# Hybrid attention and state-space layer with normalised output projection and MLP

A Trainium2 kernel in Tile, and a series of changes to it. Each change is traced through the code, then its result is given.

The kernel runs one layer in phases: `prep_ssm` builds discretised state-space tables, `phase_u` projects the inputs, `phase_att` runs windowed attention beside the state scan, `phase_out` joins the two branches, and `phase_mlp` applies the feed-forward part. Most fp32 products go through `split` and `mm3`, which form a high and a low part of each operand and add three matmuls in PSUM. PSUM banks come from the tags `mm` with 6 slots and `bg` with 2 slots, and SBUF tiles rotate through small per-tag slot counts. The code is written under `tc.manual_schedule()`, so each engine's order is the written order. Waits between engines come from the tracked accesses to each tile, and a slot is reused once its earlier tile's accesses are done.

## The inputs

The reference program's inputs, by name, type and shape:

~~~text
x_prompt: float32 [1, 2048, 1024]
x_sample: float32 [8, 4, 1024]
cache_k_win: float32 [1, 8, 128, 2, 64]
cache_v_win: float32 [1, 8, 128, 2, 64]
state_ssm_re: float32 [1, 8, 32, 64]
state_ssm_im: float32 [1, 8, 32, 64]
meta_tokens: float32 [16, 1024]
norm_mix_pre: float32 [1, 1024]
w_in: float32 [1, 1024, 1280]
attn_sinks: float32 [1, 8]
ssm_a_re: float32 [1, 32, 64]
ssm_a_im: float32 [1, 32, 64]
ssm_log_dt: float32 [1, 32]
ssm_b_re: float32 [1, 32, 64, 16]
ssm_b_im: float32 [1, 32, 64, 16]
ssm_c_re: float32 [1, 32, 16, 64]
ssm_c_im: float32 [1, 32, 16, 64]
ssm_d: float32 [1, 32, 16]
w_glu: float32 [1, 512, 512]
norm_att_out: float32 [1, 512]
norm_ssm_out: float32 [1, 512]
w_out: float32 [1, 1024, 1024]
norm_mix_post: float32 [1, 1024]
norm_mlp_pre: float32 [1, 1024]
w_up: float32 [1, 1024, 4096]
w_down: float32 [1, 4096, 1024]
norm_mlp_post: float32 [1, 1024]
~~~

## The kernel

This version passes the check below. Parts that the changes do not touch are left out, as marked.

~~~python
import math
from contextlib import ExitStack
import concourse.bass as bass
import concourse.tile as tile
from concourse import mybir
from concourse._compat import with_exitstack
import concourse._compat as _compat
def _warn_once_fixed(msg, *args, **kwargs):
    kwargs.pop("level", None)
    pass
_compat.warn_once_per_call_stack = _warn_once_fixed
_compat.log.warn_once_per_call_stack = _warn_once_fixed
try:
    import concourse.bass as _b
    _b.log.warn_once_per_call_stack = _warn_once_fixed
except Exception:
    pass
F32 = mybir.dt.float32
F32R = mybir.dt.float32r
AF = mybir.ActivationFunctionType
OP = mybir.AluOpType
AX = mybir.AxisListType
PSUM = bass.MemoryType.PSUM
DRAM = bass.MemoryType.DRAM
D = 1024
NT = 16
NX = 48
NS = 32
NH = 8
FF = 4096
NF = FF // 128
G = 32
NPR = 16
L8 = 8
NC = 276
NCP = 258
NCY = 268
BLK = 264
EPS = 1e-6
NEG = -1e30
MAGIC = 12582912.0
TWO_PI = 2.0 * math.pi
# ... lines 43 to 45 left out
E32 = 2.7182817459106445
EREST = (math.e - E32) / E32
GK = math.sqrt(2.0 / math.pi)
def ap(t, offset, dims):
    return bass.AP(tensor=t.tensor, offset=t.offset + offset, ap=[list(x) for x in dims])
@with_exitstack
def hymba_step(ctx: ExitStack, tc: tile.TileContext, A, O):
    nc = tc.nc
    PE, ACT, DVE, POOL, SP = nc.tensor, nc.scalar, nc.vector, nc.gpsimd, nc.sync
    dram = ctx.enter_context(tc.tile_pool(name="dram", bufs=1, space=DRAM))
    cst = ctx.enter_context(tc.tile_pool(name="cst", bufs=1))
    ps = ctx.enter_context(tc.tile_pool(name="ps", bufs=1, space=PSUM))
    ctx.enter_context(tc.manual_schedule())
    def pool(stack, name, bufs=1):
        return stack.enter_context(tc.tile_pool(name=name, bufs=bufs, reuse_waits="tile"))
    def mm_bank():
        return ps.tile([128, 512], F32, tag="mm", name="mm", bufs=6)
    def bg_bank():
        return ps.tile([128, 512], F32, tag="bg", name="bg", bufs=2)
    def r(t):
        return t.bitcast(F32)
    def split(hi, lo, src, scale=None):
        if scale is None:
            ACT.activation(hi, src, AF.Copy)
            DVE.tensor_tensor(lo, src, r(hi), op=OP.subtract)
        else:
            ACT.activation(hi, src, AF.Copy, scale=scale)
            DVE.scalar_tensor_tensor(lo, src, scale, r(hi), op0=OP.mult, op1=OP.subtract)
    def mm3(out, lhs, rhs, start, stop):
        (ah, al), (bh, bl) = lhs, rhs
        PE.matmul(out, ah, bh, start=start, stop=False)
        PE.matmul(out, ah, bl, start=False, stop=False)
        PE.matmul(out, al, bh, start=False, stop=stop)
    UD = dram.tile([512, L8, NC], F32, name="UD")
    YD = dram.tile([512, L8, NCY], F32, name="YD")
    KD = dram.tile([4, 32, 4 * 240], F32, name="KD")
    BD = dram.tile([NPR, 128, 512], F32, name="BD")
    ED = dram.tile([NPR, 128, 2 * NCP], F32, name="ED")
    ATD = dram.tile([NT, 128, 512], F32, name="ATD")
    H1D = dram.tile([NT * 128 + NS, D], F32, name="H1D")
    HTD = dram.tile([D, NT * 128 + NS], F32, name="HTD")
    ident = cst.tile([128, 128], F32, name="ident")
    SP.dma_start(ident, A["ident"])
    gmix = cst.tile([128, 8], F32, name="gmix")
    SP.dma_start(gmix, A["g_mix"])
    gcat = cst.tile([128, 8], F32, name="gcat")
    gmlp = cst.tile([128, 8], F32, name="gmlp")
    nhalf = cst.tile([128, 32], F32, name="nhalf")
    POOL.memset(nhalf, -0.5)
    ones = cst.tile([128, 2], F32, name="ones")
    POOL.memset(ones, 1.0)
    rstd = cst.tile([128, NT + 1], F32, name="rstd")
    POOL.memset(rstd, 0.0)
    rq = cst.tile([128, NT + 1], F32, name="rq")
    negsink = cst.tile([128, NH], F32, name="negsink")
    sinkS = cst.tile([128, 2], F32, name="sinkS")
    a4 = cst.tile([128, 2, NPR], F32, name="a4")
    r8 = cst.tile([128, NPR], F32, name="r8")
    fin = cst.tile([128, 2, NPR], F32, name="fin")
    h0 = cst.tile([128, 2, NPR, 8], F32, name="h0")
    fins = cst.tile([128, 2, NPR, 8], F32, name="fins")
    qTs = cst.tile([64, 2, NH, NS], F32R, name="qTs")
    kTs = cst.tile([64, 2, 2, NS], F32R, name="kTs")
    vns = cst.tile([NX, 2, 128], F32R, name="vns")
    attS = cst.tile([128, 4, NS], F32, name="attS")
    def pow_rstd(out, ss, tmp, n, p=128):
        DVE.tensor_scalar(tmp, ss, 1.0 / n, EPS, op0=OP.mult, op1=OP.add)
        POOL.tensor_tensor(out, tmp, nhalf[:p, :tmp.shape[-1]], op=OP.pow)
    def w_rows(ap_, k, c0, n):
        return ap_[k * 128:(k + 1) * 128, c0:c0 + n]
    def prep_ssm(pp):
        def t(shape, name, tag=None, bufs=1):
            return pp.tile(shape, F32, name=name, tag=tag or name, bufs=bufs)
        are, aim, ldt = (t([128, NPR], n) for n in ("are", "aim", "ldt"))
        SP.dma_start(are, A["a_re"])
        SP.dma_start(aim, A["a_im"])
        for j in range(2):
            SP.dma_start(ldt[64 * j:64 * j + 64], ap(A["log_dt"], j, [[0, 64], [2, NPR]]))
        bc = t([128, 4, NPR, 16], "bc")
        for n, m in enumerate(("b_re", "b_im", "c_re", "c_im")):
            SP.dma_start(bc[:, n], A[m])
        dsk = t([32, NPR], "dsk")
# ... lines 128 to 131 left out
        SP.dma_start(h0[:, 1], A["s_im"])
        nidx = t([128, 9, NPR], "nidx")
        POOL.iota(nidx, pattern=[[-1, 9], [0, NPR]], base=8, channel_multiplier=0,
                  allow_small_or_imprecise_dtypes=True)
        cidx = t([128, NCP], "cidx")
        POOL.iota(cidx, pattern=[[1, NCP]], base=1, channel_multiplier=0,
                  allow_small_or_imprecise_dtypes=True)
        yield
        ebase = t([128, NPR], "ebase")
        POOL.memset(ebase, E32)
        def exp(out, x, tmp):
            POOL.tensor_tensor(out, ebase, x, op=OP.pow)
            DVE.scalar_tensor_tensor(tmp, x, EREST, out, op0=OP.mult, op1=OP.mult)
            DVE.tensor_tensor(out, out, tmp, op=OP.add)
        sm = [t([128, NPR], f"sm{i}") for i in range(10)]
        dt, ardt, aidt, kk, rr, f1, f8, mag, x0, x1 = sm
        exp(dt, ldt, x0)
        DVE.tensor_tensor(ardt, are, dt, op=OP.mult)
        DVE.tensor_tensor(aidt, aim, dt, op=OP.mult)
        DVE.tensor_scalar(kk, aidt, 1.0 / TWO_PI, MAGIC, op0=OP.mult, op1=OP.add)
        DVE.tensor_scalar(kk, kk, MAGIC, None, op0=OP.subtract)
        DVE.scalar_tensor_tensor(rr, kk, -C1, aidt, op0=OP.mult, op1=OP.add)
        DVE.scalar_tensor_tensor(rr, kk, -C2, rr, op0=OP.mult, op1=OP.add)
        DVE.scalar_tensor_tensor(rr, kk, -C3, rr, op0=OP.mult, op1=OP.add)
        DVE.tensor_scalar(f1, rr, 1.0 / TWO_PI, None, op0=OP.mult)
        mg = t([128, 9, NPR], "mg")
        exp(mg[:, 7], ardt, x0)
        DVE.memset(mg[:, 8], 1.0)
        DVE.tensor_tensor(mg[:, 6], mg[:, 7], mg[:, 7], op=OP.mult)
        DVE.tensor_tensor(mg[:, 5], mg[:, 6], mg[:, 7], op=OP.mult)
        DVE.tensor_tensor(mg[:, 4], mg[:, 6], mg[:, 6], op=OP.mult)
        DVE.tensor_tensor(mg[:, 0:4], mg[:, 4:8], mg[:, 4, None, :].to_broadcast([128, 4, NPR]), op=OP.mult)
        DVE.tensor_copy(r8, mg[:, 0])
        yield
        def wrap(eng, out, u, tmp, shift):
            if shift:
                eng.tensor_scalar(tmp, u, shift, MAGIC, op0=OP.add, op1=OP.add)
                eng.tensor_scalar(tmp, tmp, MAGIC, shift, op0=OP.subtract, op1=OP.subtract)
            else:
                eng.tensor_scalar(tmp, u, MAGIC, MAGIC, op0=OP.add, op1=OP.subtract)
            eng.tensor_tensor(out, u, tmp, op=OP.subtract)
        f1h = pp.tile([128, NPR], F32R, name="f1h")
        f1l = t([128, NPR], "f1l")
# ... lines 175 to 177 left out
        cs9 = t([128, 2, 9, NPR], "cs9")
        bh = r(f1h)[:, None, :].to_broadcast([128, 9, NPR])
        bl = f1l[:, None, :].to_broadcast([128, 9, NPR])
        DVE.tensor_tensor(u9, nidx, bh, op=OP.mult)
        wrap(DVE, u9, u9, k9, 0.0)
        DVE.tensor_tensor(k9, nidx, bl, op=OP.mult)
        DVE.tensor_tensor(u9, u9, k9, op=OP.add)
        wrap(DVE, cs9[:, 1], u9, k9, 0.0)
# ... lines 186 to 188 left out
        for n in range(2):
            DVE.tensor_tensor(pd[:, n], cs9[:, n], mg, op=OP.mult)
        DVE.tensor_copy(a4, pd[:, :, 4, :])
        yield
        pr1, pi1 = pd[:, 0, 7, :], pd[:, 1, 7, :]
        nr, den, cr, ci = (t([128, NPR], n) for n in ("nr", "den", "cr", "ci"))
        DVE.tensor_scalar(nr, pr1, 1.0, None, op0=OP.subtract)
        DVE.tensor_tensor(x0, are, are, op=OP.mult)
        DVE.tensor_tensor(x1, aim, aim, op=OP.mult)
        DVE.tensor_tensor(den, x0, x1, op=OP.add)
        DVE.reciprocal(den, den)
        DVE.tensor_tensor(x0, nr, are, op=OP.mult)
        DVE.tensor_tensor(x1, pi1, aim, op=OP.mult)
        DVE.tensor_tensor(x0, x0, x1, op=OP.add)
        DVE.tensor_tensor(cr, x0, den, op=OP.mult)
        DVE.tensor_tensor(x0, pi1, are, op=OP.mult)
        DVE.tensor_tensor(x1, nr, aim, op=OP.mult)
        DVE.tensor_tensor(x0, x0, x1, op=OP.subtract)
        DVE.tensor_tensor(ci, x0, den, op=OP.mult)
        bb = t([128, 2, NPR, 16], "bb")
        t16 = t([128, NPR, 16], "t16")
        crb = cr[:, :, None].to_broadcast([128, NPR, 16])
        cib = ci[:, :, None].to_broadcast([128, NPR, 16])
        DVE.tensor_tensor(bb[:, 0], bc[:, 0], crb, op=OP.mult)
        DVE.tensor_tensor(t16, bc[:, 1], cib, op=OP.mult)
# ... lines 214 to 217 left out
        bd = t([128, 2, NPR, 32], "bd")
        POOL.memset(bd, 0.0)
        for j in range(2):
            DVE.tensor_copy(bd[64 * j:64 * j + 64, :, :, 16 * j:16 * j + 16],
                            bb[64 * j:64 * j + 64])
        ddg = t([32, NPR, 16], "ddg")
        DVE.tensor_tensor(ddg, dsk[:, :, None].to_broadcast([32, NPR, 16]),
                          eye2[:, None, :].to_broadcast([32, NPR, 16]), op=OP.mult)
        kts = [t([32, 4, 240], f"kt{i}") for i in range(2)]
        for kt in kts:
            POOL.memset(kt, 0.0)
        f8h = pp.tile([128, NPR], F32R, name="f8h")
        f8l = t([128, NPR], "f8l")
        DVE.tensor_scalar(f8, f1, 8.0, None, op0=OP.mult)
        wrap(DVE, f8, f8, x0, 0.0)
        DVE.tensor_copy(f8h, f8)
        DVE.tensor_tensor(f8l, f8, r(f8h), op=OP.subtract)
        yield
        def etab(pr):
            ev = t([128, 2, NCP], "ev", bufs=2)
            u, k = t([128, NCP], "eu"), t([128, NCP], "ek")
            h, l = r(f8h)[:, pr:pr + 1], f8l[:, pr:pr + 1]
            POOL.tensor_scalar(u, cidx, h, None, op0=OP.mult)
            wrap(POOL, u, u, k, 0.0)
            POOL.tensor_scalar(k, cidx, l, None, op0=OP.mult)
            POOL.tensor_tensor(u, u, k, op=OP.add)
            wrap(POOL, ev[:, 1], u, k, 0.0)
            wrap(POOL, ev[:, 0], u, k, 0.25)
            ACT.activation(ev, ev, AF.Sin, scale=6.283185)
            SP.dma_start(ED[pr], ev.rearrange("p a c -> p (a c)"))
# ... lines 248 to 305 left out
    def advance(gen, n=1):
        for _ in range(n):
            next(gen, None)
    def phase_u():
        with ExitStack() as es:
# ... lines 311 to 313 left out
            wh = [pw.tile([128, 512], F32R, name=f"uwh{k}") for k in range(8)]
            wl = [pw.tile([128, 512], F32R, name=f"uwl{k}") for k in range(8)]
            U = pw.tile([128, 4, L8, NC], F32, name="U")
            rr = pw.tile([128, NT * 128 + NX], F32, name="rr")
            ss = pw.tile([128, NT + 1], F32, name="ss")
            sst = pw.tile([128, NT + 1], F32, name="sst")
            xts = {}
            def load_x(b):
                n = BLK if b < 7 else 248
                xr = px.tile([128, 8, BLK], F32, name="xr", tag="xr", bufs=2)
                src = A["xT"][:, b * BLK:b * BLK + n].rearrange("(k p) t -> p k t", p=128)
                step = 1 if b == 0 else 4
                for k in range(0, 8, step):
                    if b == 0:
                        wr = pw.tile([128, 512], F32, name="wr", tag="wr", bufs=3)
# ... lines 329 to 335 left out
            def xsplit(b, xr, n, k, step):
                if b not in xhl:
                    xhl[b] = (px.tile([128, 8, BLK], F32R, name="xh", tag="xh", bufs=2),
                              px.tile([128, 8, BLK], F32R, name="xl", tag="xl", bufs=2))
                xh, xl = xhl[b]
                split(xh[:, k:k + step, :n], xl[:, k:k + step, :n], xr[:, k:k + step, :n])
            def stat(i):
                xt = px.tile([128, D], F32, name="xtok", tag="xtok", bufs=3)
                p = 128 if i < NT else NX
                SP.dma_start(xt[:p], A["x_prompt"][i * 128:(i + 1) * 128] if i < NT else A["x_extra"])
                ACT.activation(xt[:p], xt[:p], AF.Square, accum_out=ss[:p, i:i + 1])
# ... lines 347 to 422 left out
    def phase_att():
        with ExitStack() as es:
# ... lines 425 to 427 left out
            masks = pw.tile([128, 3, 256], F32, name="masks")
            cs = pw.tile([128, NT + 1, 2, 16], F32, name="cs")
# ... lines 430 to 435 left out
            kTr = [pw.tile([128, 2, 4, 128], F32R, name=f"kT{n}") for n in range(2)]
            vr = [pw.tile([128, 4, 2, 192], F32R, name=f"v{n}") for n in range(2)]
# ... lines 438 to 440 left out
            qh = [pw.tile([128, 768], F32R, name=f"qwh{k}") for k in range(8)]
            ql = [pw.tile([128, 768], F32R, name=f"qwl{k}") for k in range(8)]
            X = {}
            def load_x(i):
                n = 128 if i < NT else NX
                xr = wk.tile([128, 8, 128], F32, name="axr", tag="axr", bufs=2)
                src = A["xT"][:, 16 + 128 * i:144 + 128 * i] if i < NT else A["xT_extra"]
                SP.dma_start(xr[:, :, :n], src.rearrange("(k p) t -> p k t", p=128))
                X[i] = [xr, n]
            def split_x(i):
                xr, n = X[i]
                xh = wk.tile([128, 8, 128], F32R, name="axh", tag="axh", bufs=2)
                xl = wk.tile([128, 8, 128], F32R, name="axl", tag="axl", bufs=2)
                split(xh[:, :, :n], xl[:, :, :n], xr[:, :, :n])
                X[i] = (xh, xl, n)
            QK, QT = {}, {}
            def qkv(i):
# ... lines 458 to 464 left out
                t = wk.tile([128, 10, 64], F32, name="qk", tag="qk", bufs=2)
# ... lines 466 to 471 left out
                vh, vl = (vr[m][:n, s, :, 64:128] for m in range(2))
                ACT.activation(vh, vp, AF.Copy, scale=rstd[:n, i:i + 1])
                DVE.scalar_tensor_tensor(vl, vp, rstd[:n, i:i + 1], r(vh), op0=OP.mult, op1=OP.subtract)
                if i >= NT - 1:
                    v = wk.tile([128, 128], F32, name="vraw")
                    ACT.activation(v[:n], pkv[:n, 128:256], AF.Copy, scale=rstd[:n, i:i + 1])
                    if i < NT:
                        SP.dma_start(O["v_p"], v)
# ... lines 480 to 483 left out
            def rope(i):
                t = QK[i]
                n = X[i][2]
                c = cs[:n, i, 0, None, :].to_broadcast([n, 10, 16])
                sn = cs[:n, i, 1, None, :].to_broadcast([n, 10, 16])
                a = wk.tile([128, 10, 16], F32, name="ra", tag="ra", bufs=2)
                b = wk.tile([128, 10, 16], F32, name="rb", tag="rb", bufs=2)
# ... lines 491 to 498 left out
                kd = wk.tile([128, 2, 2, 64], F32, name="kd", tag="kd", bufs=2)
                DVE.tensor_copy(kd[:n], t[:n, 8:10, None, :].to_broadcast([n, 2, 2, 64]))
                QK[i] = (t, kd)
            def tr(i):
                t, kd = QK[i]
                n = X[i][2]
                s = (i if i < NT else 3) % 4
                pk = mm_bank()
                for kv in range(2):
                    PE.transpose(pk[:, 128 * kv:128 * kv + n], kd[:n, kv].rearrange("p a d -> p (a d)"),
                                 ident[:n, :n])
                src = pk[:, :256].rearrange("p (k t) -> p k t", k=2)[:, :, :n]
                split(kTr[0][:, :, s, :n], kTr[1][:, :, s, :n], src)
                if i < NT:
                    pq = mm_bank()
                    for hp in range(4):
                        PE.transpose(pq[:, 128 * hp:128 * hp + 128],
                                     t[:, 2 * hp:2 * hp + 2].rearrange("p h d -> p (h d)"), ident)
                    h = wk.tile([128, 512], F32R, name="qTh", tag="qTh", bufs=2)
                    l = wk.tile([128, 512], F32R, name="qTl", tag="qTl", bufs=2)
# ... lines 519 to 521 left out
                for n2 in range(2):
                    DVE.tensor_copy(kTs[:, n2], kTr[n2].bitcast(F32)[:64, :, s, :NS])
                pq = mm_bank()
                for h in range(NH):
                    PE.transpose(pq[:64, n * h:n * h + n], t[:n, h, :], ident[:n, :n])
                src = pq[:64, :n * NH].rearrange("p (h t) -> p h t", h=NH)[:, :, :NS]
                split(qTs[:, 0], qTs[:, 1], src)
            def slots(i):
                c, p = i % 4, (i - 1) % 4
                return (p, c) if p < c else (c, p)
            SM = {}
            def scores(i):
# ... lines 534 to 536 left out
                e = wk.tile([128, NH, 256], F32, name="e", tag="e", bufs=2)
                mx = wk.tile([128, 4, NH], F32, name="mx", tag="mx", bufs=2)
                for kv in range(2):
                    pts = [mm_bank(), mm_bank()]
                    for u in range(2):
                        hp = 2 * kv + u
                        ops = []
                        for j in range(2):
                            sl = slice(64 * j, 64 * j + 64)
                            kk = [kTr[n][sl, kv, a:b + 1:b - a, :] for n in range(2)]
                            qq = [x[sl, 128 * hp:128 * hp + 128] for x in (h, l)]
                            ops.append((pts[j][:, 256 * u:256 * u + 256], qq, kk))
                        for x, (qi, ki) in enumerate(((0, 0), (0, 1), (1, 0))):
                            for o_, qq, kk in ops:
                                PE.matmul(o_, qq[qi], kk[ki], start=(x == 0), stop=(x == 2))
                    for j in range(2):
                        for u in range(2):
                            hd = 4 * kv + 2 * u + j
                            DVE.tensor_tensor_reduce(e[:, hd], pts[j][:, 256 * u:256 * u + 256], masks[:, m], 1.0,
                                                     -3e38, op0=OP.add, op1=OP.max,
                                                     accum_out=mx[:, 0, hd:hd + 1])
                SM[i] = (e, mx)
            def softmax(i):
                e, mx = SM[i]
                DVE.scalar_tensor_tensor(mx[:, 1], mx[:, 0], -1.0, negsink, op0=OP.mult, op1=OP.min)
                DVE.tensor_tensor(mx[:, 2], mx[:, 1], negsink, op=OP.subtract)
                for h in range(NH):
                    ACT.activation(e[:, h], e[:, h], AF.Exp, bias=mx[:, 1, h:h + 1],
                                   accum_out=mx[:, 3, h:h + 1])
                ACT.activation(mx[:, 2], mx[:, 2], AF.Exp)
            def normal(i):
                e, mx = SM[i]
                DVE.tensor_tensor(mx[:, 3], mx[:, 3], mx[:, 2], op=OP.add)
                DVE.reciprocal(mx[:, 3], mx[:, 3])
                for h in range(NH):
                    DVE.tensor_scalar(e[:, h], e[:, h], mx[:, 3, h:h + 1], None, op0=OP.mult)
            PT = {}
            def ptrans(i, kv):
                e, _ = SM[i]
                for kb in range(2):
                    pt = mm_bank()
                    for pos in range(4):
                        h = 4 * kv + 2 * (pos % 2) + pos // 2
                        PE.transpose(pt[:, 128 * pos:128 * pos + 128], e[:, h, 128 * kb:128 * kb + 128], ident)
                    h_ = wk.tile([128, 512], F32R, name="PTh", tag="PTh", bufs=3)
                    l_ = wk.tile([128, 512], F32R, name="PTl", tag="PTl", bufs=3)
                    split(h_, l_, pt)
                    PT[i, kv, kb] = (h_, l_)
            PO = {}
            def pv(i, kv):
                if kv == 0:
                    PO[i] = mm_bank()
                po = PO[i]
                sl = slots(i)
                n = 0
                for kb in range(2):
                    for par in range(2):
                        c0 = 64 if par == 0 else 0
                        vv = [vr[m][:, sl[kb], kv, c0:c0 + 128] for m in range(2)]
                        pp = [x[:, 256 * par:256 * par + 256] for x in PT[i, kv, kb]]
                        mm3(po[:, 256 * kv:256 * kv + 256], vv, pp, n == 0, n == 3)
                        n += 1
                if kv == 1:
                    at = wk.tile([128, 512], F32, name="at", tag="at", bufs=2)
                    ACT.activation(at, po, AF.Copy)
                    SP.dma_start(ATD[i], at)
            SX, SS, SH = {}, {}, {}
            wz = [sp.tile([128, 2, 2, 192], F32R, name=f"wz{n}") for n in range(2)]
            for n in range(2):
                POOL.memset(wz[n].bitcast(F32), 0.0)
            def s_load(pr):
                x = sp.tile([128, 2, NC], F32, name="sx", tag="sx", bufs=2)
                bt = sp.tile([128, 4, 128], F32, name="sb", tag="sb", bufs=2)
                tt = sp.tile([128, 2, 128], F32, name="st", tag="st", bufs=2)
                et = sp.tile([128, 2, NCP], F32, name="se", tag="se", bufs=2)
# ... lines 612 to 619 left out
            def s_in(pr):
                x, bt, tt, et = SX[pr]
                xh = sp.tile([128, 2, NC], F32R, name="sxh", tag="sxh", bufs=1)
                xl = sp.tile([128, 2, NC], F32R, name="sxl", tag="sxl", bufs=1)
# ... lines 624 to 628 left out
                cth = sp.tile([128, 4, 128], F32R, name="cth", tag="cth", bufs=1)
                ctl = sp.tile([128, 4, 128], F32R, name="ctl", tag="ctl", bufs=1)
# ... lines 631 to 638 left out
            def s_scan(pr):
                xh, xl, cth, ctl, et, pS = SS[pr]
                sr, si = pS[0][:, :NCP], pS[1][:, :NCP]
                z = sp.tile([128, 2, NCP], F32, name="sz", tag="sz", bufs=1)
                t = sp.tile([128, 2, NCP], F32, name="sq", tag="sq", bufs=1)
# ... lines 644 to 652 left out
                g = sp.tile([128, 2, NCP], F32, name="sg", tag="sg", bufs=1)
# ... lines 654 to 656 left out
                h = sp.tile([128, 2, NCY], F32, name="sh", tag="sh", bufs=2)
# ... lines 658 to 660 left out
                t = sp.tile([128, 2, NCP], F32, name="sq", tag="sq", bufs=1)
# ... lines 662 to 669 left out
                hh = sp.tile([128, 2, NCY], F32R, name="shh", tag="shh", bufs=2)
                hl = sp.tile([128, 2, NCY], F32R, name="shl", tag="shl", bufs=2)
                split(hh, hl, h)
                SH[pr] = (hh, hl)
            def s_out(pr):
                xh, xl, cth, ctl, et, pS = SS[pr]
                hh, hl = SH[pr]
                y = sp.tile([128, 2, NCY], F32, name="sy", tag="sy", bufs=2)
# ... lines 678 to 688 left out
            for k in range(8):
                wr = wk.tile([128, 768], F32, name="qwr", tag="axr", bufs=2)
# ... lines 691 to 730 left out
            ft = sp.tile([128, 1, NPR, 8], F32, name="ft")
# ... lines 732 to 737 left out
    def phase_out():
        with ExitStack() as es:
            pg = pool(es, "gw")
            NTK = NT * 128 + NS
            gh = pg.tile([128, 4, 512], F32R, name="gh")
            gl = pg.tile([128, 4, 512], F32R, name="gl")
            for k in range(4):
                wr = pg.tile([128, D], F32, name="owr", tag="owr", bufs=2)
# ... lines 746 to 749 left out
            gpost = pg.tile([128, D], F32, name="gpost")
            SP.dma_start(gpost, ap(A["g_post"], 0, [[0, 128], [1, D]]))
            so = pg.tile([128, 4, NTK], F32, name="so")
            oh = [pg.tile([128, D], F32R, name=f"oh{k}") for k in range(8)]
            ol = [pg.tile([128, D], F32R, name=f"ol{k}") for k in range(8)]
            def w_out(k):
                wr = pg.tile([128, D], F32, name="owr", tag="owr", bufs=2)
                SP.dma_start(wr, w_rows(A["w_out"], k, 0, D))
                split(oh[k], ol[k], wr, gcat[:, k:k + 1])
            def sample(pp):
                vraw = pp.tile([128, 8, 128], F32, name="cv")
                SP.dma_start(vraw, A["cache_v"].rearrange("b w d -> w b d"))
                mask = pp.tile([128, 1056], F32, name="smask")
# ... lines 763 to 765 left out
                vc = [pp.tile([128, 8, 128], F32R, name=f"svc{n}") for n in range(2)]
                split(vc[0], vc[1], vraw)
                yield
                for kv in range(2):
                    kr = pp.tile([64, 1024], F32, name="kr", tag="kr", bufs=1)
                    SP.dma_start(kr, A["ckT"][:, kv])
                    kT = [pp.tile([64, 1056], F32R, name=f"skT{n}", tag=f"skT{n}", bufs=1) for n in range(2)]
# ... lines 773 to 775 left out
                    st = pp.tile([128, 8], F32, name="sst", tag="sst", bufs=2)
                    e = pp.tile([128, 1056], F32, name="se_", tag="se_", bufs=1)
# ... lines 778 to 794 left out
                    pT = [pp.tile([128, 9, 128], F32R, name=f"spT{n}", tag=f"spT{n}", bufs=1) for n in range(2)]
# ... lines 796 to 811 left out
                    o2 = pp.tile([128, 2, 64], F32, name="so2", tag="so2", bufs=2)
# ... lines 813 to 821 left out
            with ExitStack() as es2:
# ... lines 823 to 825 left out
                Z = {}
                def z_load(s):
                    u = pz.tile([128, 4, NCY], F32, name="zu", tag="zu", bufs=2)
                    SP.dma_start(u, ap(YD, (7 - s) * NCY, [[L8 * NCY, 128], [128 * L8 * NCY, 4], [1, NCY]]))
                    q = pz.tile([128, 4, NCY], F32, name="zq", tag="zq", bufs=1)
# ... lines 831 to 835 left out
                    zh = pz.tile([128, 4, NCY], F32R, name="zh", tag="zh", bufs=2)
                    zl = pz.tile([128, 4, NCY], F32R, name="zl", tag="zl", bufs=2)
                    split(zh, zl, u)
                    Z[s] = (u, zh, zl)
                def glu(s):
                    u, zh, zl = Z[s]
                    for ct in range(4):
# ... lines 843 to 846 left out
                        t = pz.tile([128, NCY], F32, name="zt", tag="zt", bufs=2)
# ... lines 848 to 866 left out
            def load(i):
                p = 128 if i < NT else NS
                x = wk.tile([128, D], F32, name="px", tag="px", bufs=2)
                SP.dma_start(x[:p], A["x_prompt"][128 * i:128 * i + 128] if i < NT else A["x_extra"][:NS])
                if i < NT:
                    at = wk.tile([128, 512], F32, name="pat", tag="pat", bufs=2)
                    SP.dma_start(at, ATD[i])
                    at = at.rearrange("p (k t) -> p k t", k=4)
                else:
                    at = attS
                P3[i] = [x, at, p]
            def prep(i):
                x, at, p = P3[i]
                st = wk.tile([128, 12], F32, name="pst", tag="pst", bufs=3)
                hi = wk.tile([128, 8, 128], F32R, name="pah", tag="pah", bufs=2)
                lo = wk.tile([128, 8, 128], F32R, name="pal", tag="pal", bufs=2)
                ss = so[:, :, 128 * i:128 * i + p]
                split(hi[:, 0:4, :p], lo[:, 0:4, :p], at)
                split(hi[:, 4:8, :p], lo[:, 4:8, :p], ss)
                q = wk.tile([128, 2, 4, 128], F32, name="pq", tag="pq", bufs=1)
                ACT.activation(q[:, 0, :, :p], at, AF.Square)
                ACT.activation(q[:, 1, :, :p], ss, AF.Square)
                q2 = wk.tile([128, 2, 2, 128], F32, name="pq2", tag="pq2", bufs=1)
                POOL.tensor_tensor(q2[:, :, :, :p], q[:, :, 0:2, :p], q[:, :, 2:4, :p], op=OP.add)
                q3 = wk.tile([128, 2, 128], F32, name="pq3", tag="pq3", bufs=2)
                POOL.tensor_tensor(q3[:, :, :p], q2[:, :, 0, :p], q2[:, :, 1, :p], op=OP.add)
                P3[i] = [x, p, st, hi, lo, q3]
            def proj(i):
                x, p, st, hi, lo, q3 = P3[i]
                o = wk.tile([128, D], F32, name="po", tag="po", bufs=2)
                sq = wk.tile([128, D], F32, name="psq", tag="psq", bufs=1)
                for hf in range(2):
                    c = slice(512 * hf, 512 * hf + 512)
                    pa, pb = mm_bank(), mm_bank()
                    for pt, k0 in ((pa, 0), (pb, 4)):
                        for k in range(k0, k0 + 4):
                            mm3(pt[:p], (hi[:, k, :p], lo[:, k, :p]), (oh[k][:, c], ol[k][:, c]),
                                k == k0, k == k0 + 3)
                    if hf == 0:
                        pn = bg_bank()
                        for n in range(2):
                            PE.matmul(pn[:p, 2 * n:2 * n + 2], q3[:, n, :p], ones, start=True, stop=True)
                        DVE.tensor_scalar(st[:p, 0:2], pn[:p, 0:4:2], 1.0 / 512, EPS, op0=OP.mult, op1=OP.add)
                        POOL.tensor_tensor(st[:p, 2:4], st[:p, 0:2], nhalf[:p, :2], op=OP.pow)
                    ACT.activation(o[:p, c], pa[:p], AF.Copy, scale=st[:p, 2:3])
                    DVE.scalar_tensor_tensor(o[:p, c], pb[:p], st[:p, 3:4], o[:p, c], op0=OP.mult, op1=OP.add)
                    ACT.activation(sq[:p, c], o[:p, c], AF.Square, accum_out=st[:p, 4 + hf:5 + hf])
                P3[i] = [x, p, st, o, sq]
            def post(i):
                x, p, st, o, sq = P3[i]
                DVE.tensor_tensor(st[:p, 6:7], st[:p, 4:5], st[:p, 5:6], op=OP.add)
                pow_rstd(st[:p, 7:8], st[:p, 6:7], st[:p, 6:7], D, p)
                DVE.scalar_tensor_tensor(o[:p], o[:p], st[:p, 7:8], gpost[:p], op0=OP.mult, op1=OP.mult)
                DVE.tensor_tensor(x[:p], x[:p], o[:p], op=OP.add)
                SP.dma_start(H1D[128 * i:128 * i + p], x[:p])
                ACT.activation(sq[:p], x[:p], AF.Square, accum_out=st[:p, 8:9])
                pow_rstd(st[:p, 9:10], st[:p, 8:9], st[:p, 8:9], D, p)
                ACT.activation(o[:p], x[:p], AF.Copy, scale=st[:p, 9:10])
            def turn(i):
                x, p, st, o, sq = P3[i]
                ht = wk.tile([128, 8, 128], F32, name="pht", tag="pht", bufs=2)
                for c in range(2):
                    pt = bg_bank().rearrange("p (k t) -> p k t", k=4)
                    for k in range(4):
                        PE.transpose(pt[:, k, :p], o[:p, 128 * (4 * c + k):128 * (4 * c + k) + 128], ident[:p, :p])
                    DVE.tensor_tensor(ht[:, 4 * c:4 * c + 4, :p], pt[:, :, :p],
                                      gmlp[:, 4 * c:4 * c + 4, None].to_broadcast([128, 4, p]), op=OP.mult)
                SP.dma_start(HTD[:, 128 * i:128 * i + p].rearrange("(k p) t -> p k t", p=128), ht[:, :, :p])
            load(0)
            prep(0)
            load(1)
            for i in range(NT + 1):
# ... lines 939 to 941 left out
                post(i)
                if i + 2 <= NT:
                    load(i + 2)
                if i:
                    turn(i - 1)
            turn(NT)
    def phase_mlp():
        with ExitStack() as es:
            wp = pool(es, "mw")
            hp = pool(es, "mh")
            yp = pool(es, "my")
            gpost = yp.tile([128, D], F32, name="mgpost")
            SP.dma_start(gpost, ap(A["g_mlp_post"], 0, [[0, 128], [1, D]]))
            CH = 4
            NCH = NF // CH
            blocks = [(512 * b, 512 + (NS if b == 3 else 0)) for b in range(4)]
            hh = [hp.tile([128, 544], F32R, name=f"hh{k}") for k in range(8)]
            hl = [hp.tile([128, 544], F32R, name=f"hl{k}") for k in range(8)]
            HR = {}
            def load_h(b):
                t0, T = blocks[b]
                hr = hp.tile([128, 8, 544], F32, name="hr")
                for c in range(2):
                    SP.dma_start(hr[:, 4 * c:4 * c + 4, :T],
                                 HTD[512 * c:512 * c + 512, t0:t0 + T].rearrange("(k p) t -> p k t", p=128))
                HR[b] = hr
            def split_h(b):
                T = blocks[b][1]
                for k in range(8):
                    split(hh[k][:, :T], hl[k][:, :T], HR[b][:, k, :T])
            WU, WD, WUr, WDr = {}, {}, {}, {}
            units = [(b, c, j) for b in range(4) for c in range(NCH) for j in range(CH)]
            def load_u(n):
                if n >= len(units):
                    return
                b, c, j = units[n]
                f = CH * c + j
                t = wp.tile([128, 8, 128], F32, name="wur", tag="wur", bufs=3)
                SP.dma_start(t, A["w_up"][:, 128 * f:128 * f + 128].rearrange("(k p) f -> p k f", p=128))
                WUr[n] = t
            def split_u(n):
                if n >= len(units):
                    return
                h = wp.tile([128, 8, 128], F32R, name="wuh", tag="wuh", bufs=2)
                l = wp.tile([128, 8, 128], F32R, name="wul", tag="wul", bufs=2)
                split(h, l, WUr.pop(n))
                WU[n] = (h, l)
            dn = [(b, c, hf, j) for b in range(4) for c in range(NCH) for hf in range(2) for j in range(CH)]
            def load_d(n):
                if n >= len(dn):
                    return
                b, c, hf, j = dn[n]
                f = CH * c + j
                t = wp.tile([128, 512], F32, name="wdr", tag="wdr", bufs=4)
                SP.dma_start(t, A["w_down"][128 * f:128 * f + 128, 512 * hf:512 * hf + 512])
                WDr[n] = t
            def split_d(n):
                if n >= len(dn):
                    return
                b, c, hf, j = dn[n]
                h = wp.tile([128, 512], F32R, name="wdh", tag="wdh", bufs=8)
                l = wp.tile([128, 512], F32R, name="wdl", tag="wdl", bufs=8)
                split(h, l, WDr.pop(n))
                WD[b, c, hf, j] = (h, l)
            AT = {}
            def up(n):
                b, c, j = units[n]
                T = blocks[b][1]
                h, l = WU.pop(n)
                ah = hp.tile([128, 544], F32R, name="ah", tag="ah", bufs=8)
                al = hp.tile([128, 544], F32R, name="al", tag="al", bufs=8)
                parts = [(0, 512)] if T == 512 else [(0, T // 2), (T // 2, T // 2)]
                for s0, n_ in parts:
# ... lines 1015 to 1018 left out
                    a = hp.tile([128, 512], F32, name="a", tag="a", bufs=2)[:, :n_]
                    rl = hp.tile([128, 512], F32, name="rl", tag="rl", bufs=2)[:, :n_]
# ... lines 1021 to 1024 left out
            Y = {}
            H1 = {}
            def down(b, c, hf, tt):
                t0, T = blocks[b]
                p = min(128, T - 128 * tt)
                if (b, tt) not in Y:
                    Y[b, tt] = yp.tile([128, D], F32, name="y", tag=f"y{tt}", bufs=1)
# ... lines 1032 to 1041 left out
                if c == NCH - 1 and hf == 0:
                    h1 = yp.tile([128, D], F32, name="h1", tag="h1", bufs=2)
# ... lines 1044 to 1047 left out
            def final(b, tt, p, row):
                y, h1 = Y[b, tt][:p], H1[b, tt][:p]
                st = yp.tile([128, 4], F32, name="yst", tag="yst", bufs=2)
                sq = yp.tile([128, D], F32, name="ysq", tag="ysq", bufs=1)
                ACT.activation(sq[:p], y, AF.Square, accum_out=st[:p, 0:1])
                pow_rstd(st[:p, 2:3], st[:p, 0:1], st[:p, 1:2], D, p)
                DVE.scalar_tensor_tensor(y, y, st[:p, 2:3], gpost[:p], op0=OP.mult, op1=OP.mult)
                DVE.tensor_tensor(y, y, h1, op=OP.add)
                dst = O["y_p"][row:row + p] if row < NT * 128 else O["y_s"][row - NT * 128:row - NT * 128 + p]
                SP.dma_start(dst, y)
# ... lines 1058 to 1097 left out
_OUTS = {
# ... lines 1099 to 1101 left out
def _layout(inputs):
# ... lines 1103 to 1148 left out
    kp = np.concatenate([np.tile(np.arange(128) - 128, 8), np.tile(np.arange(4), 8)])
# ... lines 1150 to 1153 left out
def _unlayout(o):
    kw = lambda t: t.reshape(1, 1, 128, 2, 64)
    ks = lambda t: t.reshape(1, 8, 128, 2, 64)
    sp = [o["st_p"][n].T.reshape(1, 1, 32, 64) for n in range(2)]
    ss = [o["st_s"][n].reshape(128, 16, 8).transpose(2, 1, 0).reshape(1, 8, 32, 64) for n in range(2)]
    return (o["y_p"].reshape(1, 2048, 1024), o["y_s"].reshape(8, 4, 1024), kw(o["k_p"]), kw(o["v_p"]),
            sp[0], sp[1], ks(o["k_s"]), ks(o["v_s"]), ss[0], ss[1])
def kernel(**inputs):
# ... lines 1162 to 1168 left out
    for name, a in _layout(inputs).items():
        arrays[f"in_{name}_dram"] = a
        args[name] = nc.dram_tensor(f"in_{name}_dram", a.shape, _mybir.dt.from_np(a.dtype), kind="ExternalInput").ap()
    for name, shape in _OUTS.items():
        outs[name] = nc.dram_tensor(f"out_{name}_dram", shape, F32, kind="ExternalOutput").ap()
# ... lines 1174 to 1179 left out
~~~

## The check

Each version is built for the chip and then run in the instruction-level simulator with its race detector on. The run must end, and the outputs must be finite and agree with the reference within bounds. A version can fail by a data race (a PSUM bank conflict among them), a semaphore race, a deadlock, NaN or inf, wrong values, a read of memory that it has not written, or a refusal by the build. The simulator fills memory that was never written with NaN and refuses most reads of bytes that still belong to an earlier tile. Tile gives a tile its slot at its first write; tiles of one tag take their slots in the order in which the code first writes them, while other ready work may be reordered; a deadlock over slots is found when the kernel is built.

## Change 1, to the kernel above

This one passes the check and is taken as given; later changes start from it.

~~~diff
--- before.py
+++ after.py
@@ -43,8 +43,6 @@
 C1 = 6.28125
 C2 = 0.00193500518798828125
 C3 = 3.019916050684333e-07
-E32 = 2.7182817459106445
-EREST = (math.e - E32) / E32
 GK = math.sqrt(2.0 / math.pi)
 def ap(t, offset, dims):
     return bass.AP(tensor=t.tensor, offset=t.offset + offset, ap=[list(x) for x in dims])
@@ -137,15 +135,9 @@
         POOL.iota(cidx, pattern=[[1, NCP]], base=1, channel_multiplier=0,
                   allow_small_or_imprecise_dtypes=True)
         yield
-        ebase = t([128, NPR], "ebase")
-        POOL.memset(ebase, E32)
-        def exp(out, x, tmp):
-            POOL.tensor_tensor(out, ebase, x, op=OP.pow)
-            DVE.scalar_tensor_tensor(tmp, x, EREST, out, op0=OP.mult, op1=OP.mult)
-            DVE.tensor_tensor(out, out, tmp, op=OP.add)
         sm = [t([128, NPR], f"sm{i}") for i in range(10)]
         dt, ardt, aidt, kk, rr, f1, f8, mag, x0, x1 = sm
-        exp(dt, ldt, x0)
+        ACT.activation(dt, ldt, AF.Exp)
         DVE.tensor_tensor(ardt, are, dt, op=OP.mult)
         DVE.tensor_tensor(aidt, aim, dt, op=OP.mult)
         DVE.tensor_scalar(kk, aidt, 1.0 / TWO_PI, MAGIC, op0=OP.mult, op1=OP.add)
@@ -155,13 +147,10 @@
         DVE.scalar_tensor_tensor(rr, kk, -C3, rr, op0=OP.mult, op1=OP.add)
         DVE.tensor_scalar(f1, rr, 1.0 / TWO_PI, None, op0=OP.mult)
         mg = t([128, 9, NPR], "mg")
-        exp(mg[:, 7], ardt, x0)
-        DVE.memset(mg[:, 8], 1.0)
-        DVE.tensor_tensor(mg[:, 6], mg[:, 7], mg[:, 7], op=OP.mult)
-        DVE.tensor_tensor(mg[:, 5], mg[:, 6], mg[:, 7], op=OP.mult)
-        DVE.tensor_tensor(mg[:, 4], mg[:, 6], mg[:, 6], op=OP.mult)
-        DVE.tensor_tensor(mg[:, 0:4], mg[:, 4:8], mg[:, 4, None, :].to_broadcast([128, 4, NPR]), op=OP.mult)
-        DVE.tensor_copy(r8, mg[:, 0])
+        DVE.tensor_tensor(mg, nidx, ardt[:, None, :].to_broadcast([128, 9, NPR]), op=OP.mult)
+        ACT.activation(mg, mg, AF.Exp)
+        DVE.tensor_scalar(x0, ardt, 8.0, None, op0=OP.mult)
+        ACT.activation(r8, x0, AF.Exp)
         yield
         def wrap(eng, out, u, tmp, shift):
             if shift:
~~~

## Change 2, on top of change 1

~~~diff
--- before.py
+++ after.py
@@ -43,6 +43,8 @@
 C1 = 6.28125
 C2 = 0.00193500518798828125
 C3 = 3.019916050684333e-07
+E32 = 2.7182817459106445
+EREST = (math.e - E32) / E32
 GK = math.sqrt(2.0 / math.pi)
 def ap(t, offset, dims):
     return bass.AP(tensor=t.tensor, offset=t.offset + offset, ap=[list(x) for x in dims])
@@ -525,25 +527,17 @@
                 m = 2 if i == 0 else (1 if i % 4 == 0 else 0)
                 e = wk.tile([128, NH, 256], F32, name="e", tag="e", bufs=2)
                 mx = wk.tile([128, 4, NH], F32, name="mx", tag="mx", bufs=2)
-                for kv in range(2):
-                    pts = [mm_bank(), mm_bank()]
-                    for u in range(2):
-                        hp = 2 * kv + u
-                        ops = []
-                        for j in range(2):
-                            sl = slice(64 * j, 64 * j + 64)
-                            kk = [kTr[n][sl, kv, a:b + 1:b - a, :] for n in range(2)]
-                            qq = [x[sl, 128 * hp:128 * hp + 128] for x in (h, l)]
-                            ops.append((pts[j][:, 256 * u:256 * u + 256], qq, kk))
-                        for x, (qi, ki) in enumerate(((0, 0), (0, 1), (1, 0))):
-                            for o_, qq, kk in ops:
-                                PE.matmul(o_, qq[qi], kk[ki], start=(x == 0), stop=(x == 2))
+                for hp in range(4):
+                    pt = mm_bank()
                     for j in range(2):
-                        for u in range(2):
-                            hd = 4 * kv + 2 * u + j
-                            DVE.tensor_tensor_reduce(e[:, hd], pts[j][:, 256 * u:256 * u + 256], masks[:, m], 1.0,
-                                                     -3e38, op0=OP.add, op1=OP.max,
-                                                     accum_out=mx[:, 0, hd:hd + 1])
+                        sl = slice(64 * j, 64 * j + 64)
+                        kk = [kTr[n][sl, hp // 2, a:b + 1:b - a, :] for n in range(2)]
+                        qq = [x[sl, 128 * hp:128 * hp + 128] for x in (h, l)]
+                        mm3(pt[:, 256 * j:256 * j + 256], qq, kk, True, True)
+                    for j in range(2):
+                        DVE.tensor_tensor_reduce(e[:, 2 * hp + j], pt[:, 256 * j:256 * j + 256], masks[:, m], 1.0,
+                                                 -3e38, op0=OP.add, op1=OP.max,
+                                                 accum_out=mx[:, 0, 2 * hp + j:2 * hp + j + 1])
                 SM[i] = (e, mx)
             def softmax(i):
                 e, mx = SM[i]
~~~

The change restores two module constants and rewrites `scores` so that each head pair uses one bank `pt`, running both heads through `mm3` in turn. Two things are to be checked: whether the first head's sums in `pt` stay intact while the second head's group starts in the same bank from other rows, and whether each `e` and `mx` column still receives the head that `softmax` and `ptrans` expect.

`mm_bank()` gives `pt` 512 fp32 columns, exactly one 2 KiB bank. `mm3(pt[:, 256 * j:256 * j + 256], qq, kk, True, True)` issues three matmuls for j = 0 and then three for j = 1. The second group's `start` clears the bank's written bits, but the first group has no accumulation left to issue, so the bits are not what breaks. The rows are: `sl` is 0:64 for j = 0 and 64:128 for j = 1, two different row tiles. The third matmul of j = 0, from `l`, is followed at once by the first of j = 1, from `h`. Both write 128 partitions, all four quadrants, of that bank. `mm3` contains no wait, and program order on PE lets row tiles run together. The Trainium skill's PSUM page forbids two row tiles in one bank and quadrant at once; 256 columns raise the collision on a chip too. The race occurs at `hp` = 0.

`tr` puts head 2·`hp` + j at rows 64·j, and `hp // 2` picks its key head. Column `2 * hp + j` of `e` and `mx` is thus the right head; the bank alone fails.

Verdict: it fails with a data race.

Result: the version failed with a data race.

~~~text
PsumBankConflict: PSUM bank conflict (core 0): PE WRITE(mm_2029) and the earlier PE WRITE(mm_2029) both use PSUM bank 2, partitions 0-31, and nothing orders them: the earlier instruction is PE instruction #976 and engine PE is only synchronized with PE instructions through #973. PSUM collision: two Tensor Engine matmuls from different row tiles (stationary operands at SBUF partitions 0 and 64, tiling mode 64x128) write the same PSUM bank quadrant (partitions 0-127 and 0-127) without ordering. The PE array runs different row tiles of one tiling mode concurrently; on trn2 this is NRT error 1004 (PSUM_COLLISION) at 4 or more fp32 columns per matmul and silently wrong sums at 1-2 columns. Order the two with a semaphore wait, or put them on different banks. (neuron-cc's scheduler fences such pairs, in a pass concourse does not run; Tile serializes the accesses to each PSUM bank.)
[cut]
~~~

## Change 3, on top of change 1

~~~diff
--- before.py
+++ after.py
@@ -43,6 +43,8 @@
 C1 = 6.28125
 C2 = 0.00193500518798828125
 C3 = 3.019916050684333e-07
+E32 = 2.7182817459106445
+EREST = (math.e - E32) / E32
 GK = math.sqrt(2.0 / math.pi)
 def ap(t, offset, dims):
     return bass.AP(tensor=t.tensor, offset=t.offset + offset, ap=[list(x) for x in dims])
@@ -135,9 +137,15 @@
         POOL.iota(cidx, pattern=[[1, NCP]], base=1, channel_multiplier=0,
                   allow_small_or_imprecise_dtypes=True)
         yield
+        ebase = t([128, NPR], "ebase")
+        POOL.memset(ebase, E32)
+        def exp(out, x, tmp):
+            POOL.tensor_tensor(out, ebase, x, op=OP.pow)
+            DVE.scalar_tensor_tensor(tmp, x, EREST, out, op0=OP.mult, op1=OP.mult)
+            DVE.tensor_tensor(out, out, tmp, op=OP.add)
         sm = [t([128, NPR], f"sm{i}") for i in range(10)]
         dt, ardt, aidt, kk, rr, f1, f8, mag, x0, x1 = sm
-        ACT.activation(dt, ldt, AF.Exp)
+        exp(dt, ldt, x0)
         DVE.tensor_tensor(ardt, are, dt, op=OP.mult)
         DVE.tensor_tensor(aidt, aim, dt, op=OP.mult)
         DVE.tensor_scalar(kk, aidt, 1.0 / TWO_PI, MAGIC, op0=OP.mult, op1=OP.add)
~~~

The change brings back `E32`, `EREST`, `ebase` and `exp`, and computes `dt` with `exp` while `mg` and `r8` stay on `AF.Exp`. Two things are to be checked: whether `dt` from the pow and its correction agrees with the reference closely enough for everything derived from it, and whether `ebase` and scratch `x0` are ordered correctly across the engines that write and read them.

`E32` is 2.7182817459106445, below e by 8.25e-8, so `EREST` is about 3.04e-8. `exp` forms `E32`^x on POOL, and DVE then adds x·`EREST` times that result. Since e^x equals `E32`^x·(1 + `EREST`)^x, the sum keeps the first-order term. For |x| = 10 that term is 3e-7 and the dropped remainder is near 5e-14, far below fp32 resolution. `dt` is thus the exponential of `ldt` as closely as the pow itself is computed, `ardt` and `aidt` are plain products of it, and the first kernel, which passes, forms `dt` with these same lines.

`ebase` is filled by `POOL.memset(ebase, E32)` and read by POOL's pow over the same 128 partitions, and the pow follows the memset through the tracked access to that tile. DVE's two instructions on `dt` follow the pow through the tracked access to that tile. `x0` is a separate tile of `sm`: DVE writes it as `tmp` and reads it in the add. DVE then rewrites it with `DVE.tensor_scalar(x0, ardt, 8.0, None, op0=OP.mult)`, and ACT reads it for `r8`. DVE's later `DVE.tensor_tensor(x0, are, are, op=OP.mult)` is held by that read's tracked dependency.

Verdict: it passes the check.

Result: the version passed the check.

## Change 4, on top of change 1

~~~diff
--- before.py
+++ after.py
@@ -93,7 +93,6 @@
     ones = cst.tile([128, 2], F32, name="ones")
     POOL.memset(ones, 1.0)
     rstd = cst.tile([128, NT + 1], F32, name="rstd")
-    POOL.memset(rstd, 0.0)
     rq = cst.tile([128, NT + 1], F32, name="rq")
     negsink = cst.tile([128, NH], F32, name="negsink")
     sinkS = cst.tile([128, 2], F32, name="sinkS")
@@ -928,9 +927,9 @@
                 if i + 1 <= NT:
                     prep(i + 1)
                 proj(i)
-                post(i)
                 if i + 2 <= NT:
                     load(i + 2)
+                post(i)
                 if i:
                     turn(i - 1)
             turn(NT)
~~~

The change removes the memset of `rstd` and, in the loop of `phase_out`, issues `load(i + 2)` before `post(i)`. Two things are to be checked: whether the first write of the new `px` tile can obtain one of its two slots without depending on accesses that `post(i)` issues later, and whether every element of `rstd` that is read has been written without the memset.

Tag `px` has `bufs=2`, and `load(0)` and `load(1)` fill both slots before the loop. In iteration 0, the `SP.dma_start(x[:p], ...)` of `load(2)` is the first write of a third tile. The tile of `load(0)` is still to be read by `SP.dma_start(H1D[128 * i:128 * i + p], x[:p])` in `post(0)`. Under `tc.manual_schedule()` SP keeps the written order, so that store stands behind the load. The load waits for the slot, the slot for the store, the store for the load; the other slot waits for `post(1)`, later still.

The stall spreads. `load(2)` also fetches `at`, so the splits in `prep(2)` hold ACT and DVE. PE continues: `pn` of `proj(1)` and the first `pt` of `turn(0)` take both `bg` slots, their DVE readers are stuck, and the second `pt` finds none.

`POOL.memset(rstd, 0.0)` wrote 128 partitions of 17 columns, and partitions 48 to 127 of column `NT` lose that zero. A read of them would be a second fault, seen only when instructions execute; the slot circle stops the build before that.

Verdict: it deadlocks.

Result: the version deadlocked.

~~~text
DeadlockException: Deadlock detected!
Tile px_7641 (needed by I-7642, InstDMACopy from kernel.py::858) is waiting for a slot of tag 'px' (without tag= or offset=, a tile's tag is its name) of pool 'gwork' (bufs=2); all of that tag's slots are held by px_7540, px_7558.
Tile bg_7755 (needed by I-7756, InstMatmult from kernel.py::919) is waiting for a slot of tag 'bg' (without tag= or offset=, a tile's tag is its name) of pool 'ps' (bufs=2); all of that tag's slots are held by bg_7697, bg_7749.
If the tiles on a line above must be live at the same time, raise bufs= for their tag or give some of them another tag.
  line 1162, in kernel: with _tile.TileContext(nc) as tc:
~~~

## Change 5, on top of change 1

~~~diff
--- before.py
+++ after.py
@@ -93,7 +93,6 @@
     ones = cst.tile([128, 2], F32, name="ones")
     POOL.memset(ones, 1.0)
     rstd = cst.tile([128, NT + 1], F32, name="rstd")
-    POOL.memset(rstd, 0.0)
     rq = cst.tile([128, NT + 1], F32, name="rq")
     negsink = cst.tile([128, NH], F32, name="negsink")
     sinkS = cst.tile([128, 2], F32, name="sinkS")
@@ -525,25 +524,17 @@
                 m = 2 if i == 0 else (1 if i % 4 == 0 else 0)
                 e = wk.tile([128, NH, 256], F32, name="e", tag="e", bufs=2)
                 mx = wk.tile([128, 4, NH], F32, name="mx", tag="mx", bufs=2)
-                for kv in range(2):
-                    pts = [mm_bank(), mm_bank()]
-                    for u in range(2):
-                        hp = 2 * kv + u
-                        ops = []
-                        for j in range(2):
-                            sl = slice(64 * j, 64 * j + 64)
-                            kk = [kTr[n][sl, kv, a:b + 1:b - a, :] for n in range(2)]
-                            qq = [x[sl, 128 * hp:128 * hp + 128] for x in (h, l)]
-                            ops.append((pts[j][:, 256 * u:256 * u + 256], qq, kk))
-                        for x, (qi, ki) in enumerate(((0, 0), (0, 1), (1, 0))):
-                            for o_, qq, kk in ops:
-                                PE.matmul(o_, qq[qi], kk[ki], start=(x == 0), stop=(x == 2))
+                for hp in range(4):
+                    pt = mm_bank()
                     for j in range(2):
-                        for u in range(2):
-                            hd = 4 * kv + 2 * u + j
-                            DVE.tensor_tensor_reduce(e[:, hd], pts[j][:, 256 * u:256 * u + 256], masks[:, m], 1.0,
-                                                     -3e38, op0=OP.add, op1=OP.max,
-                                                     accum_out=mx[:, 0, hd:hd + 1])
+                        sl = slice(64 * j, 64 * j + 64)
+                        kk = [kTr[n][sl, hp // 2, a:b + 1:b - a, :] for n in range(2)]
+                        qq = [x[sl, 128 * hp:128 * hp + 128] for x in (h, l)]
+                        mm3(pt[:, 256 * j:256 * j + 256], qq, kk, True, True)
+                    for j in range(2):
+                        DVE.tensor_tensor_reduce(e[:, 2 * hp + j], pt[:, 256 * j:256 * j + 256], masks[:, m], 1.0,
+                                                 -3e38, op0=OP.add, op1=OP.max,
+                                                 accum_out=mx[:, 0, 2 * hp + j:2 * hp + j + 1])
                 SM[i] = (e, mx)
             def softmax(i):
                 e, mx = SM[i]
@@ -928,9 +919,9 @@
                 if i + 1 <= NT:
                     prep(i + 1)
                 proj(i)
-                post(i)
                 if i + 2 <= NT:
                     load(i + 2)
+                post(i)
                 if i:
                     turn(i - 1)
             turn(NT)
~~~

The change removes the memset of `rstd`, gives each head pair in `scores` one bank `pt`, and issues `load(i + 2)` before `post(i)` in `phase_out`. Two things are to be checked: whether every element of `rstd` that is read has an earlier write, and whether the new `px` tile can obtain one of two slots without depending on accesses that `post(i)` issues later.

`POOL.memset(rstd, 0.0)` wrote all 128 partitions of the 17 columns. `stat` squares only `NX` = 48 rows for column `NT`, so partitions 48 to 127 of that column lose their zero. A read of them would be a fault of the run. The new `pt` is one, where row tiles 0:64 and 64:128 write one bank with no wait between them. Both need executed instructions, and slots are settled earlier, at build.

Tag `px` has `bufs=2`; `load(0)` and `load(1)` hold both slots when the loop begins. In iteration 0 `load(2)` issues `SP.dma_start(x[:p], ...)` for a third tile. The first slot is freed only after `SP.dma_start(H1D[128 * i:128 * i + p], x[:p])` of `post(0)`, which `tc.manual_schedule()` keeps behind that load on SP. Load waits for slot, slot for store, store for load, while the second slot needs `post(1)`.

The `at` fetch of `load(2)` is stuck too, so `prep(2)` stops ACT and DVE. PE then fills both `bg` slots with `pn` of `proj(1)` and one `pt` of `turn(0)`; the next `pt` also waits forever.

Verdict: it deadlocks.

Result: the version deadlocked.

~~~text
DeadlockException: Deadlock detected!
Tile px_7641 (needed by I-7642, InstDMACopy from kernel.py::850) is waiting for a slot of tag 'px' (without tag= or offset=, a tile's tag is its name) of pool 'gwork' (bufs=2); all of that tag's slots are held by px_7540, px_7558.
Tile bg_7755 (needed by I-7756, InstMatmult from kernel.py::911) is waiting for a slot of tag 'bg' (without tag= or offset=, a tile's tag is its name) of pool 'ps' (bufs=2); all of that tag's slots are held by bg_7697, bg_7749.
If the tiles on a line above must be live at the same time, raise bufs= for their tag or give some of them another tag.
  line 1154, in kernel: with _tile.TileContext(nc) as tc:
~~~
